# A change to a kernel

A Trainium2 kernel in raw Bass for eight cores. Each change is traced through the code before it is run; then its result is given, and at the end why.

## The inputs

From the reference program:

~~~python
D_MODEL = 1024
BATCH = 8
SEQ = 4096
DEPTH = 1
HEAD_DIM = 64
MIX_WIDTH = D_MODEL
ATTN_WIDTH = MIX_WIDTH // 2
SGU_WIDTH = MIX_WIDTH - ATTN_WIDTH
N_Q_HEADS = ATTN_WIDTH // HEAD_DIM
N_KV_HEADS = 2
Q_PER_KV = N_Q_HEADS // N_KV_HEADS
KV_WIDTH = N_KV_HEADS * HEAD_DIM
N_SGU_HEADS = 8
SGU_HEAD_DIM = SGU_WIDTH // N_SGU_HEADS
WINDOW = 128
BLOCK = 128
CHUNK = 128
NORM_EPS = 1e-5
NEG_INF = -1e30
SPLIT_SIZES = (ATTN_WIDTH, KV_WIDTH, KV_WIDTH, ATTN_WIDTH, SGU_WIDTH, SGU_WIDTH, SGU_WIDTH)
IN_WIDTH = sum(SPLIT_SIZES)
kernel_name = "hybrid_swa_sink_gmlp_parallel_heads"
def setup_inputs(seed: int = 0) -> dict:
    key = jax.random.key(seed)
    ks = jax.random.split(key, 12)
    f32 = jnp.float32
    x = jax.random.normal(ks[0], (BATCH, SEQ, D_MODEL), f32)
    norm_g = 1.0 + 0.02 * jax.random.normal(ks[1], (DEPTH, D_MODEL), f32)
    w_in = jax.random.normal(ks[2], (DEPTH, D_MODEL, IN_WIDTH), f32) * D_MODEL ** -0.5
    b_in = 0.02 * jax.random.normal(ks[3], (DEPTH, IN_WIDTH), f32)
    attn_sinks = 0.5 * jax.random.normal(ks[4], (DEPTH, N_Q_HEADS), f32)
    sgu_ln_g = 1.0 + 0.02 * jax.random.normal(ks[5], (DEPTH, SGU_WIDTH), f32)
    sgu_ln_b = 0.02 * jax.random.normal(ks[6], (DEPTH, SGU_WIDTH), f32)
    sgu_w = jax.random.normal(ks[7], (DEPTH, N_SGU_HEADS, CHUNK, CHUNK), f32) * CHUNK ** -0.5
    sgu_b = 1.0 + 0.02 * jax.random.normal(ks[8], (DEPTH, N_SGU_HEADS, CHUNK), f32)
    w_out = jax.random.normal(ks[9], (DEPTH, MIX_WIDTH, D_MODEL), f32) * MIX_WIDTH ** -0.5
    b_out = 0.02 * jax.random.normal(ks[10], (DEPTH, D_MODEL), f32)
    final_norm_g = 1.0 + 0.02 * jax.random.normal(ks[11], (D_MODEL,), f32)
    return {"x": x, "norm_g": norm_g, "w_in": w_in, "b_in": b_in,
            "attn_sinks": attn_sinks, "sgu_ln_g": sgu_ln_g, "sgu_ln_b": sgu_ln_b,
            "sgu_w": sgu_w, "sgu_b": sgu_b, "w_out": w_out, "b_out": b_out,
            "final_norm_g": final_norm_g}
~~~

## The kernel

This version passes the check below. Parts that the changes do not touch are left out, as marked.

~~~python
from contextlib import ExitStack
import numpy as np
import ml_dtypes
import concourse.bass as bass
import concourse.mybir as mybir
from concourse.bass_utils import run_bass_kernel_spmd
F32 = mybir.dt.float32
BF16 = mybir.dt.bfloat16
AF = mybir.ActivationFunctionType
ALU = mybir.AluOpType
D = 1024
T = 4096
NCORES = 8
NT = T // 128
NS = T // 512
INW = 2816
EPS = 1e-5
NCB = 22
# ... lines 19 to 25 stand in the diff
LAT_PE = 0.18
LAT_DMA = 1.6
DMA_US_PER_KB = 1.024 / 310.0
TABLE_US = 1.5
MODE_US = 0.10
class Bank:
    def __init__(self, cls, size=1):
        self.cls, self.size = cls, size
        self.at = None
        self.users = []
# ... lines 36 to 42 stand in the diff
        self.final = False
class Graph:
    def __init__(self):
        self.ops = []
# ... lines 47 to 54 stand in the diff
            if k in self.lw:
                deps[id(self.lw[k])] = self.lw[k]
        for k in writes:
            if k in self.lw:
                deps[id(self.lw[k])] = self.lw[k]
            for r in self.rd.get(k, ()):
                deps[id(r)] = r
        for b in uses:
            w = b.users[0]
            deps[id(w)] = w
        o.deps = list(deps.values())
        o.after = tuple(after)
        o.alloc, o.uses = tuple(alloc), tuple(uses)
        for b in o.alloc:
            b.users.append(o)
        for b in o.uses:
            b.users.append(o)
        o.prio, o.phase, o.gate, o.mode, o.dsem, o.kb = prio, phase, gate, mode, dsem, kb
        o.n = len(self.ops)
        o.final = final
        for k in reads:
            self.rd.setdefault(k, []).append(o)
        for k in writes:
            self.lw[k] = o
            self.rd[k] = []
        self.ops.append(o)
        return o
# ... lines 82 to 87 stand in the diff
        ops = self.g.ops
        for o in ops:
            o.left = len(o.deps) + len(o.after)
            for d in o.deps + list(o.after):
                d.outs.append(o)
            for b in o.uses:
                b.left += 1
        free = {e: 0.0 for e in self.ENGS}
# ... lines 96 to 98 left out
        for o in ops:
            if o.phase is not None:
                phase_left[o.phase] = phase_left.get(o.phase, 0) + 1
        phases = sorted(phase_left)
        cur = [0]
        bank_t = [0.0] * 8
        bank_owner = [None] * 8
        bank_last = [[] for _ in range(8)]
# ... lines 107 to 112 stand in the diff
                e = d.eng
                lat = 0.0 if (e == "pe" and "pe" in o.alts) else LAT_PE if e == "pe" else LAT
                t = max(t, d.fin + lat)
            o.nready = t
            for e in o.alts:
                avail[e].append(o)
        def pick_banks(o):
            t, got, taken = 0.0, [], set()
            for b in o.alloc:
# ... lines 122 to 134 stand in the diff
                    return None
                got.append((b, best[1]))
                taken.update(range(best[1], best[1] + b.size))
                t = max(t, best[2])
# ... lines 139 to 143 left out
        while done < len(ops):
            best = None
            cp = phases[cur[0]] if cur[0] < len(phases) else 1 << 30
            for e in self.ENGS:
                eb = None
                for o in avail[e]:
                    if o.phase is not None and o.phase > cp:
                        continue
                    if o.gate is not None and o.gate > cp:
                        nxt = phases[cur[0] + 1] if cur[0] + 1 < len(phases) else None
                        if not (o.gate == nxt and phase_left[cp] <= 1):
                            continue
                    banks = None
                    est = max(free[e], o.nready)
                    if o.alloc:
                        r = pick_banks(o)
# ... lines 160 to 165 stand in the diff
                            continue
                    key = (est, o.prio, o.n)
                    if eb is None or key[0] < eb[0][0] - 0.02 or (key[0] < eb[0][0] + 0.02 and key[1:] < eb[0][1:]):
                        eb = (key, o, e, banks)
                if eb is not None and (best is None or eb[0][0] < best[0][0]):
                    best = eb
            if best is None:
                raise RuntimeError("scheduler stuck at %d of %d" % (done, len(ops)))
            (est, _, _), o, e, banks = best
            cost, fn = o.alts[e]
            for x in o.alts:
                avail[x].remove(o)
            if e == "pe":
                if mode[0] != o.mode:
                    cost += MODE_US
# ... lines 181 to 186 stand in the diff
                o.fin = dma_free[0] + LAT_DMA
            else:
                o.fin = est + cost
            order[e].append(o)
            if banks:
                for b, i in banks:
                    b.at = i
                    used[b.cls] += b.size
                    for c in range(i, i + b.size):
                        bank_owner[c] = b
# ... lines 197 to 207 left out
            if o.phase is not None:
                phase_left[o.phase] -= 1
                while cur[0] < len(phases) and phase_left[phases[cur[0]]] == 0:
                    cur[0] += 1
                    if cur[0] < len(phases):
                        w = Op()
                        w.alts, w.deps, w.alloc, w.uses, w.dsem, w.phase = {}, [self.warmed], (), (), None, None
# ... lines 215 to 225 left out
def emit(nc, order, eng_sem):
    dcount = {}
    merged = {"pe": order["pe"], "act": order["act"], "dve": order["dve"], "pool": order["pool"], "sp": order["sp"]}
    for e, ops in merged.items():
        k = 0
        for o in ops:
            if o.dsem is not None:
                dcount[id(o.dsem)] = dcount.get(id(o.dsem), 0) + 16
                o.dval = dcount[id(o.dsem)]
# ... lines 235 to 237 left out
    def program(e):
        seen = {}
        items = []
        for o in merged[e]:
            need = {}
            for d in o.deps:
                if d.eng == "pe" and e == "pe":
                    continue
                sem, val = (d.dsem, d.dval) if d.dsem is not None else (eng_sem[d.eng], d.index)
                if seen.get(id(sem), 0) >= val:
                    continue
                if need.get(id(sem), (None, 0))[1] < val:
                    need[id(sem)] = (sem, val)
            for sem, val in need.values():
                seen[id(sem)] = val
            inc = (o.dsem, 16) if o.dsem is not None else (eng_sem[e], 1)
# ... lines 254 to 257 left out
    for e in merged:
        for o in merged[e]:
            if o.final:
                finals[id(o.dsem)] = (o.dsem, max(o.dval, finals.get(id(o.dsem), (None, 0))[1]))
    def run(engine, items):
        for fn, waits, inc in items:
            for sem, val in waits:
                engine.wait_ge(sem, val)
            fn(engine).then_inc(inc[0], inc[1])
    def sync(e):
        run(e, progs["sp"])
        for sem, val in finals.values():
            e.wait_ge(sem, val)
# ... lines 271 to 276 left out
def build_program():
# ... lines 278 to 289 left out
    gf_d = din("gf_bc", [128, D])
    out_d = nc.dram_tensor("out", [T, D], F32, kind="ExternalOutput").ap()
    with ExitStack() as es:
        def sb(name, shape, dt):
            return es.enter_context(nc.sbuf_tensor(name, list(shape), dt))
        def sem(name):
            return es.enter_context(nc.semaphore(name))
        w_fm = sb("w_fm", [128, 17, 8, 128], BF16)
        w_vs = sb("w_vs", [128, 8, 512], BF16)
        w_v = sb("w_v", [128, 8, 128], BF16)
# ... lines 300 to 306 stand in the diff
        v_r = sb("v_r", [128, 12, 128], BF16)
        zaT = sb("zaT", [128, 4, 512], BF16)
        uT = sb("uT", [128, 4, 512], BF16)
# ... lines 310 to 316 stand in the diff
        junk = sb("junk", [128, D], BF16)
        ones64 = sb("ones64", [128, 64], BF16)
        esink = sb("esink", [128, 4], F32)
        bvs = sb("bvs_sb", [128, 512], F32)
        WT = sb("WT_bf", [128, 8, 128], BF16)
        Cmat = sb("Cmat", [128, 4, 128], F32)
        pa = sb("pack_a_sb", [128, PA_W], F32)
        pb = sb("pack_b_sb", [128, PB_W], F32)
        gcol, bias_fm = pa[:, PA_G:PA_G + 8], pa[:, PA_BIAS:PA_BIAS + 17]
# ... lines 326 to 332 stand in the diff
        dmy = sb("dmy", [128, 2], F32)
        st_ss = sb("st_ss", [128, 2, 4], F32)
        st_ms = sb("st_ms", [128, 2, 4], F32)
        st_rs = sb("st_rs", [128, 2, 4], F32)
        st_bn = sb("st_bn", [128, 3, 6], F32)
        st_mv = sb("st_mv", [128, 3, 2], F32)
        st_ve = sb("st_ve", [128, 3], F32)
        st_lr = sb("st_lr", [128, 3], F32)
# ... lines 341 to 356 stand in the diff
            s = sem(f"d_c{len(d_once)}")
            d_once.append(s)
            G.op(eng, lambda e: e.dma_start(out=dst, in_=src), writes=[key] if isinstance(key, str) else key, cost=0.5,
                 dsem=s, kb=kb, prio=prio, after=after)
        def warm(func):
            return lambda e: e.activation(out=dmy[:, 1:2], in_=dmy[:, 0:1], func=func)
        def load_xa(st, tt):
            after = [w_op[13 + 2 * tt]] if st == 1 else ()
            G.op("sp", lambda e: e.dma_start(out=xa[:, tt, :], in_=x_d[(4 * st + tt) * 128:(4 * st + tt + 1) * 128, :]),
                 writes=[("xa", tt)], cost=0.5, dsem=d_xa[tt], kb=512, prio=st - 1.5 + 0.01 * tt, after=after)
        for tt in range(4):
# ... lines 368 to 375 left out
        def load_w(cb):
            i = cb % 8
            if i < 4:
                stage, key, s = xe[:, i, :], [("xe", i, 0), ("xe", i, 1)], d_xe[i]
            else:
                stage, key, s = mix32[:, (i - 4) * D:(i - 3) * D], [("mst", i - 4)], d_st[i - 4]
            o = G.op("sp", lambda e: e.dma_start(out=stage, in_=win_d[cb]), writes=key, cost=0.5, dsem=s, kb=512,
                     prio=-1.4 + 0.01 * cb, after=[w_op[cb - 1]] if cb else ())
            w_op[cb] = o
            if cb in FM:
                dst = w_fm[:, FM.index(cb), :, :]
            elif cb == CB_V:
                dst = w_v[:]
            else:
                dst = w_vs[:, :, (cb - CB_VS) * 128:(cb - CB_VS + 1) * 128]
# ... lines 391 to 397 stand in the diff
                 reads=[("xa", tt)], writes=["junk", ("ss", par, tt)], cost=1.25, prio=(st - 1.0 if st > 1 else -2.0) + 0.01 * tt + 0.05)
        def rstd_x(st, tts):
            par = st % 2
            a, b = tts[0], tts[-1] + 1
            G.op("pool", lambda e: e.tensor_scalar(out=st_ms[:, par, a:b], in0=st_ss[:, par, a:b], scalar1=1.0 / D, scalar2=EPS,
                                                   op0=ALU.mult, op1=ALU.add),
                 reads=[("ss", par, t) for t in tts], writes=[("ms", par, t) for t in tts], cost=0.19, prio=st - 1.0 if st > 1 else -2.0)
            G.op("pool", lambda e: e.tensor_tensor(out=st_rs[:, par, a:b], in0=st_ms[:, par, a:b], in1=nh[:, 0:b - a], op=ALU.pow),
# ... lines 406 to 427 stand in the diff
            G.op({"dve": (0.68, lambda e: e.tensor_copy(out=out, in_=ps())), "act": (1.06, lambda e: e.activation(out=out, in_=ps(), func=AF.Copy))},
                 None, uses=[h], writes=[("xT", xb, tt)], prio=st - 0.79 + 0.04 * tt)
        def fm_group(st, cb, dst, key, func, prio):
            h = Bank("P")
            xb = st % 2
            def mm(e):
                for k in range(8):
                    ins = e.matmul(bank(h), lhsT=w_fm[:, FM.index(cb), k, :], rhs=xT[:, xb, k, :], start=(k == 0), stop=(k == 7))
                return ins
            ph = None if func is None else 3 * st + (PH_GELU if func == AF.Gelu else PH_SILU)
            G.op("pe", mm, reads=[("xT", xb, t) for t in range(4)] + [("w", cb)], cost=1.73, alloc=[h], prio=prio, mode="full", gate=ph)
            bias = bias_fm[:, FM.index(cb):FM.index(cb) + 1]
            if func is None:
                G.op({"dve": (0.745, lambda e: e.tensor_scalar(out=dst, in0=bank(h), scalar1=bias, scalar2=None, op0=ALU.add)),
                      "act": (0.69, lambda e: e.activation(out=dst, in_=bank(h), func=AF.Identity, bias=bias))},
                     None, uses=[h], reads=["c_biasfm"], writes=[key], prio=prio)
# ... lines 444 to 446 left out
        def qkv(st):
            qb, ks = st % 2, (st % 3) * 4
            v0 = st - 1.0
            for c in range(4):
                fm_group(st, CB_Q + c, qT[:, qb, c, :], ("qT", qb, c), None, v0 + 0.02 + 0.06 * c)
            fm_group(st, CB_K, kT[:, ks:ks + 4, :].rearrange("p a b -> p (a b)"), ("kT", st % 3), None, v0 + 0.26)
            h = Bank("P")
            xb = st % 2
            def mmv(e):
                for tt in range(4):
                    for k in range(8):
                        ins = e.matmul(bank(h)[:, tt * 128:(tt + 1) * 128], lhsT=xT[:, xb, k, tt * 128:(tt + 1) * 128],
# ... lines 459 to 467 stand in the diff
                    for tt in range(4):
                        for k in range(8):
                            ins = e.matmul(bank(hs[tt])[:, c * 128:(c + 1) * 128], lhsT=xT[:, 0, k, tt * 128:(tt + 1) * 128],
                                           rhs=w_vs[:, k, c * 128:(c + 1) * 128], start=(k == 0), stop=(k == 7))
                    return ins
                G.op("pe", mmvs, reads=[("xT", 0, t) for t in range(4)] + [("w", CB_VS + c)],
                     writes=[("vs0", t) for t in range(4)], cost=1.8, alloc=hs if c == 0 else (),
                     uses=() if c == 0 else hs, prio=-0.38 + 0.02 * c, mode="full")
        def vs_tile(st, tt, h=None):
            xb, vb = st % 2, (4 * st + tt) % 3
            v0 = st - 0.38 + 0.02 * tt
            if h is None:
                h = Bank("P")
                def mmvs(e):
                    for k in range(8):
                        ins = e.matmul(bank(h), lhsT=xT[:, xb, k, tt * 128:(tt + 1) * 128], rhs=w_vs[:, k, :], start=(k == 0),
                                       stop=(k == 7))
                    return ins
                G.op("pe", mmvs, reads=[("xT", xb, tt)] + [("w", CB_VS + c) for c in range(4)], cost=1.73,
                     alloc=[h], prio=v0, mode="full")
            G.op("dve", lambda e: e.tensor_tensor(out=vs_f[:, vb, :], in0=bank(h), in1=bvs[:], op=ALU.add), uses=[h],
                 reads=([("vs0", tt)] if st == 0 else []) + ["c_bvs"], writes=[("vs_f", vb)], cost=0.68, prio=v0 - 0.3)
            G.op("act", lambda e: e.activation(out=vs_f[:, vb, :], in_=vs_f[:, vb, :], func=AF.Gelu), writes=[("vs_f", vb)],
                 cost=0.6, prio=v0 - 0.3, phase=3 * st + PH_GELU)
            G.op("dve", lambda e: e.bn_stats(out=st_bn[:, vb, :], in_=vs_f[:, vb, :]), reads=[("vs_f", vb)], writes=[("bn", vb)],
                 cost=0.69, prio=v0)
            G.op("dve", lambda e: e.bn_aggr(out=st_mv[:, vb, :], in_=st_bn[:, vb, :]), reads=[("bn", vb)], writes=[("mv", vb)],
                 cost=0.18, prio=v0)
            G.op("pool", lambda e: e.tensor_scalar(out=st_ve[:, vb:vb + 1], in0=st_mv[:, vb, 1:2], scalar1=1.0, scalar2=EPS,
                                                   op0=ALU.mult, op1=ALU.add),
                 reads=[("mv", vb)], writes=[("ve", vb)], cost=0.19, prio=v0)
            G.op("pool", lambda e: e.tensor_tensor(out=st_lr[:, vb:vb + 1], in0=st_ve[:, vb:vb + 1], in1=nh[:, 0:1], op=ALU.pow),
# ... lines 500 to 506 stand in the diff
            hs = [Bank("P") if st == 0 else None for _ in range(4)]
            if st == 0:
                vs_first(hs)
            for tt in range(4):
# ... lines 511 to 516 left out
        def mix_part(st):
            mb = st % 2
            for jj in range(4):
                h = Bank("P")
                def mmg(e, jj=jj, h=h):
                    for pc in range(4):
                        for hh in range(2):
                            hd = 2 * jj + hh
                            ins = e.matmul(bank(h)[hh * 64:(hh + 1) * 64, pc * 128:(pc + 1) * 128],
                                           lhsT=vln[:, pc, hd * 64:(hd + 1) * 64], rhs=WT[:, hd, :], start=True, stop=True)
                    return ins
                v0 = st - 0.12 + 0.01 * jj
                G.op("pe", mmg, reads=[("vln", pc) for pc in range(4)] + ["WT"], cost=0.45, alloc=[h], prio=v0 - 5, mode="col")
                sb_ = jj % 2
                G.op("pool", lambda e, jj=jj: e.tensor_tensor(out=uT[:, jj, :], in0=uT[:, jj, :], in1=zsT[:, jj, :], op=ALU.mult),
                     reads=[("uT", jj), ("zsT", jj)], writes=[("uT", jj)], cost=1.27, prio=v0)
                G.op("dve", lambda e, jj=jj, h=h, sb_=sb_: e.scalar_tensor_tensor(
                    out=sgt[:, sb_, :].rearrange("p (c t) -> p c t", c=4), in0=bank(h).rearrange("p (c t) -> p c t", c=4),
# ... lines 535 to 612 stand in the diff
            v0 = st + 1.0 + 0.12 * tt
            if st == NS - 1:
                v0 = st + 0.3 + 0.1 * tt
            for hf in range(2):
                h = Bank("P")
                def mmo(e, hf=hf, h=h):
                    for ec in range(8):
                        ins = e.matmul(bank(h), lhsT=mixT[:, mb, ec, tt * 128:(tt + 1) * 128], rhs=w_out[:, ec, hf * 512:(hf + 1) * 512],
                                       start=(ec == 0), stop=(ec == 7))
                    return ins
                G.op("pe", mmo, reads=[("mixA", mb, tt)] + [("mixS", mb, jj) for jj in range(4)] + [("w_out", k) for k in range(8)],
                     cost=1.73, alloc=[h], prio=v0 + 0.05 * hf, mode="full")
                G.op("dve", lambda e, hf=hf, h=h: e.tensor_tensor(out=xe[:, s, hf * 512:(hf + 1) * 512], in0=bank(h),
                                                                  in1=xe[:, s, hf * 512:(hf + 1) * 512], op=ALU.add),
                     uses=[h], writes=[("xe", s, hf)], cost=0.68, prio=v0 - 0.5)
            G.op("act", lambda e: e.activation(out=junk[:], in_=xe[:, s, :], func=AF.Square, accum_out=st_fs[:, s:s + 1]),
                 reads=[("xe", s, 0), ("xe", s, 1)], writes=["junk", ("fs", s)], cost=1.25, prio=v0)
            G.op("pool", lambda e: e.tensor_scalar(out=st_fm[:, s:s + 1], in0=st_fs[:, s:s + 1], scalar1=1.0 / D, scalar2=EPS,
                                                   op0=ALU.mult, op1=ALU.add), reads=[("fs", s)], writes=[("fm", s)], cost=0.19, prio=v0)
            G.op("pool", lambda e: e.tensor_tensor(out=st_fr[:, s:s + 1], in0=st_fm[:, s:s + 1], in1=nh[:, 0:1], op=ALU.pow),
# ... lines 633 to 639 stand in the diff
            stage_w = LR[:].rearrange("p a (h t) -> p (a h) t", t=128)
            load_const([("LR", 0), ("LR", 1)], stage_w, wT_d, eng="sp", kb=512, prio=-0.95, after=[w_op[21]])
# ... lines 642 to 651 stand in the diff
                    for hh in range(2):
                        ins = e.matmul(bank(h)[hh * 64:(hh + 1) * 64, jj * 128:(jj + 1) * 128], lhsT=ones64[:, :], rhs=WT[:, 2 * jj + hh, :],
                                       start=True, stop=True)
                return ins
            G.op("pe", cmat_mm, reads=["ones64", "WT"], alloc=[h], cost=0.6, prio=-0.3, mode="col")
            def cm(e):
                for jj in range(4):
                    ins = e.scalar_tensor_tensor(out=Cmat[:, jj, :], in0=bank(h)[:, jj * 128:(jj + 1) * 128], scalar=lnb[:, jj:jj + 1],
                                                 in1=Cmat[:, jj, :], op0=ALU.mult, op1=ALU.add)
                return ins
# ... lines 662 to 664 left out
        def load_w_out():
            wout_v = wout_d.rearrange("(k p) c -> k p c", p=128)
            for k in range(8):
                G.op("pool", lambda e, k=k: e.dma_start(out=w_out[:, k, :], in_=wout_v[k]), reads=[("w", 21)], writes=[("w_out", k)],
                     dsem=d_wo[k], kb=512, cost=0.6, prio=-0.1)
        for cb in range(NCB):
            load_w(cb)
        for tt in range(4):
# ... lines 673 to 682 left out
        for st in range(NS):
# ... lines 684 to 704 left out
        for tt in range(4):
# ... lines 706 to 713 left out
def _host_layout(inp):
# ... lines 715 to 720 left out
    b_p = b_in[cols].reshape(NCB, 128)
    rows = np.concatenate([hp, np.arange(512, 1024)])
    f32 = np.float32
    shared = {
        "w_in": w_p,
        "w_out": w_out[rows, :],
        "bvs_bc": np.broadcast_to(b_p[CB_VS:CB_VS + 4].reshape(1, 512), (128, 512)),
        "sgu_wT": np.asarray(inp["sgu_w"])[0].transpose(2, 0, 1),
        "bsB": np.repeat(np.asarray(inp["sgu_b"])[0].reshape(4, 2, 1, 128), 64, axis=2).reshape(4, 128, 128).transpose(1, 0, 2),
        "bout_bc": np.broadcast_to(np.asarray(inp["b_out"])[0], (128, D)),
        "gf_bc": np.broadcast_to(np.asarray(inp["final_norm_g"]), (128, D)),
    }
# ... lines 733 to 744 stand in the diff
    x = np.asarray(inputs["x"], dtype=np.float32)
    shared = _host_layout(inputs)
    if "nc" not in _NC_CACHE:
        _NC_CACHE["nc"] = build_program()
    nc = _NC_CACHE["nc"]
    in_maps = []
    for c in range(NCORES):
        m = dict(shared)
        m["x"] = np.ascontiguousarray(x[c])
# ... lines 754 to 757 left out
~~~

## The check

Each version is built for the chip and then run in the instruction-level simulator with its race detector on. The run must end, and the outputs must be finite and agree with the reference within bounds. A version can fail by a data race, a semaphore race, a deadlock, NaN or inf, wrong values, a read of memory that it has not written, or a refusal by the build. The simulator fills memory that was never written with NaN and refuses most reads of bytes that still belong to an earlier tile.

## Change 1, to the kernel above

~~~diff
--- before.py
+++ after.py
@@ -19,7 +19,7 @@
 CB_Q, CB_K, CB_V, CB_U, CB_VS, CB_ZS, CB_ZA = 0, 4, 5, 6, 10, 14, 18
 FM = [0, 1, 2, 3, 4, 6, 7, 8, 9, 14, 15, 16, 17, 18, 19, 20, 21]
 PA_G, PA_BIAS, PA_ID, PA_W = 0, 8, 25, 89
-PB_SINK, PB_LNB, PB_LNG, PB_BV, PB_MP, PB_MC, PB_W = 0, 4, 8, 12, 140, 204, 268
+PB_SINK, PB_LNB, PB_LNG, PB_BV, PB_MZ, PB_MT, PB_MC, PB_W = 0, 4, 8, 12, 140, 204, 236, 300
 PH_GELU, PH_SILU, PH_EXP = 0, 1, 2
 PH_FUNC = (AF.Gelu, AF.Silu, AF.Exp)
 LAT = 0.10
@@ -36,7 +36,7 @@
         self.left = 0
 class Op:
     __slots__ = ("alts", "deps", "alloc", "uses", "prio", "phase", "gate", "mode", "dsem", "kb", "n", "left", "outs",
-                 "eng", "fn", "fin", "index", "dval", "nready", "final", "after")
+                 "eng", "fn", "fin", "index", "dval", "nready", "final", "after", "port")
     def __init__(self):
         self.outs = []
         self.fin = None
@@ -47,8 +47,9 @@
         self.lw = {}
         self.rd = {}
     def op(self, eng, fn, reads=(), writes=(), cost=0.1, prio=0.0, alloc=(), uses=(), phase=None, gate=None, mode=None,
-           dsem=None, kb=0, final=False, after=()):
+           dsem=None, kb=0, final=False, after=(), port=False):
         o = Op()
+        o.port = port
         o.alts = eng if isinstance(eng, dict) else {eng: (cost, fn)}
         deps = {}
         for k in reads:
@@ -82,6 +83,7 @@
 class Scheduler:
     ENGS = ("pe", "act", "dve", "pool", "sp")
     CAPS = {"S": 4, "V": 2, "P": 4}
+    PLACES = {"S": (0,), "V": (4, 6), "P": (6, 7, 5, 4)}
     def __init__(self, graph, warm, warmed):
         self.g, self.warm, self.warmed = graph, warm, warmed
     def run(self):
@@ -107,6 +109,7 @@
         used = {c: 0 for c in self.CAPS}
         dma_free = [0.0]
         mode = [None]
+        port = [0.0]
         def now_ready(o):
             t = 0.0
             for d in o.deps:
@@ -122,13 +125,12 @@
                 if used[b.cls] + b.size + sum(x.size for x, _ in got if x.cls == b.cls) > self.CAPS[b.cls]:
                     return None
                 best = None
-                for i in range(0, 8, b.size):
+                for pref, i in enumerate(self.PLACES[b.cls]):
                     cells = range(i, i + b.size)
                     if any(bank_owner[c] is not None or c in taken for c in cells):
                         continue
                     ti = max(bank_t[c] for c in cells)
-                    mate = bank_owner[i ^ 1] is None and (i ^ 1) not in taken
-                    key = (max(ti, free["pe"]), mate, ti)
+                    key = (max(ti, free["pe"]), pref)
                     if best is None or key < best[0]:
                         best = (key, i, ti)
                 if best is None:
@@ -160,6 +162,8 @@
                         if r is None:
                             continue
                         est, banks = max(est, r[0]), r[1]
+                    if e == "pool" and o.dsem is None and o.alts[e][0] > 0.3 or e == "dve" and o.port:
+                        est = max(est, port[0])
                     if len(o.alts) > 1:
                         mine = est + o.alts[e][0]
                         if any(max(free[x], o.nready) + c < mine - 1e-9 for x, (c, _) in o.alts.items() if x != e):
@@ -181,6 +185,8 @@
                 mode[0] = o.mode
             o.eng, o.fn = e, fn
             free[e] = est + cost
+            if e == "pool" and o.dsem is None and cost > 0.3 or e == "dve" and o.port:
+                port[0] = est + cost
             if o.dsem is not None:
                 start = max(dma_free[0], est + cost + 0.5)
                 dma_free[0] = start + o.kb * DMA_US_PER_KB
@@ -300,7 +306,7 @@
         w_out = sb("w_out_bf", [128, 8, D], BF16)
         xa = sb("xa", [128, 4, D], F32)
         xe = sb("xe", [128, 4, D], F32)
-        xn = sb("xn", [128, 3, D], BF16)
+        xn = sb("xn", [128, 4, D], BF16)
         xT = sb("xT", [128, 2, 8, 512], BF16)
         qT = sb("qT", [128, 2, 4, 512], BF16)
         kT = sb("kT", [128, 12, 128], BF16)
@@ -310,7 +316,8 @@
         zsT = sb("zsT", [128, 4, 512], BF16)
         vs_f = sb("vs_f", [128, 3, 512], F32)
         vln = sb("vln", [128, 4, 512], BF16)
-        PT = sb("PT", [128, 2, 2, 1024], BF16)
+        PT = sb("PT", [128, 2, 2, 768], BF16)
+        msk = sb("msk", [128, 2, 768], BF16)
         LR = sb("LR", [128, 2, 512], F32)
         mixT = sb("mixT", [128, 2, 8, 512], BF16)
         sgt = sb("sgt", [128, 2, 512], F32)
@@ -326,7 +333,7 @@
         ident = pa[:, PA_ID:PA_W].bitcast(BF16)
         lnb, lng = pb[:, PB_LNB:PB_LNB + 4], pb[:, PB_LNG:PB_LNG + 4]
         bv_bc = pb[:, PB_BV:PB_BV + 128]
-        mask = [pb[:, PB_MP:PB_MC].bitcast(BF16), pb[:, PB_MC:PB_W].bitcast(BF16)]
+        mz, mt, mc = (pb[:, a:b].bitcast(BF16) for a, b in ((PB_MZ, PB_MT), (PB_MT, PB_MC), (PB_MC, PB_W)))
         bout = sb("bout_sb", [128, D], F32)
         gf = sb("gf_sb", [128, D], F32)
         nh = sb("neghalf", [128, 4], F32)
@@ -341,16 +348,18 @@
         st_fs = sb("st_fs", [128, 4], F32)
         st_fm = sb("st_fm", [128, 4], F32)
         st_fr = sb("st_fr", [128, 4], F32)
-        pp = [es.enter_context(nc.psum_tensor(f"pp{i}", [128, 2, 512], F32)) for i in range(4)]
+        pp = es.enter_context(nc.psum_tensor("pp", [128, 8, 512], F32))
         def bank(h):
-            return pp[h.at // 2][:, h.at % 2, :]
-        def bank2(h):
-            return pp[h.at // 2][:].rearrange("p a b -> p (a b)")
+            return pp[:, h.at, :]
+        def banks(h):
+            return pp[:, h.at:h.at + h.size, :]
         eng_sem = {e: sem("s_" + e) for e in ("pe", "act", "dve", "pool")}
         d_xa = [sem(f"d_xa{i}") for i in range(4)]
         d_xe = [sem(f"d_xe{i}") for i in range(4)]
         d_st = [sem(f"d_st{i}") for i in range(4)]
         d_wo = [sem(f"d_wo{i}") for i in range(8)]
+        d_ac = [sem(f"d_ac{i}") for i in range(4)]
+        d_tr = [sem(f"d_tr{i}") for i in range(4)]
         G = Graph()
         d_once = []
         def load_const(key, dst, src, eng="act", kb=64, prio=0.0, after=()):
@@ -391,7 +400,7 @@
             src = stage.rearrange("p (k c) -> p k c", k=8)
             gb = gcol.unsqueeze(2).to_broadcast([128, 8, 128])
             fn = lambda e: e.tensor_tensor(out=dst, in0=src, in1=gb, op=ALU.mult)
-            G.op({"dve": (1.22, fn), "pool": (2.6, fn)}, None, reads=key + ["c_gcol"], writes=[("w", cb)], prio=-1.0 + 0.01 * cb)
+            G.op({"dve": (1.22, fn), "pool": (2.6, fn)}, None, reads=key + ["c_gcol"], writes=[("w", cb)], prio=-1.0 + 0.01 * cb, port=True)
         def square_x(st, tt):
             par = st % 2
             G.op("act", lambda e: e.activation(out=junk[:], in_=xa[:, tt, :], func=AF.Square, accum_out=st_ss[:, par, tt:tt + 1]),
@@ -406,22 +415,26 @@
                  reads=[("ms", par, t) for t in tts] + ["nh"], writes=[("rs", par, t) for t in tts], cost=0.57, prio=st - 1.0 if st > 1 else -2.0)
         def scale_x(st, tt):
             par = st % 2
-            fa = lambda e: e.activation(out=xn[:, tt % 3, :], in_=xa[:, tt, :], func=AF.Copy, scale=st_rs[:, par, tt:tt + 1])
-            fd = lambda e: e.tensor_scalar(out=xn[:, tt % 3, :], in0=xa[:, tt, :], scalar1=st_rs[:, par, tt:tt + 1], scalar2=None,
+            fa = lambda e: e.activation(out=xn[:, tt % 4, :], in_=xa[:, tt, :], func=AF.Copy, scale=st_rs[:, par, tt:tt + 1])
+            fd = lambda e: e.tensor_scalar(out=xn[:, tt % 4, :], in0=xa[:, tt, :], scalar1=st_rs[:, par, tt:tt + 1], scalar2=None,
                                            op0=ALU.mult)
-            G.op({"act": (1.16, fa), "dve": (0.85, fd)}, None, reads=[("xa", tt), ("rs", par, tt)], writes=[("xn", tt % 3)],
-                 prio=(st - 0.9 if st > 1 else -2.0) + 0.01 * tt)
+            G.op({"act": (1.16, fa), "dve": (0.75, fd)}, None, reads=[("xa", tt), ("rs", par, tt)], writes=[("xn", tt % 4)],
+                 prio=(st - 0.9 if st > 1 else -2.0) + 0.01 * tt, port=True)
             if st + 1 < NS:
                 load_xa(st + 1, tt)
         def transpose_x(st, tt):
+            xb = st % 2
+            if st > 1:
+                G.op("sp", lambda e: e.dma_start_transpose(out=xT[:, xb, :, tt * 128:(tt + 1) * 128], in_=xn[:, tt % 4, :]),
+                     reads=[("xn", tt % 4)], writes=[("xT", xb, tt)], cost=0.5, dsem=d_tr[tt], kb=400, prio=st - 0.8 + 0.04 * tt)
+                return
             h = Bank("P")
-            xb = st % 2
             def tr(e):
                 pt = bank(h).bitcast(BF16).rearrange("p (c t) -> p c t", c=8)
                 for c in range(8):
-                    ins = e.transpose(pt[:, c, :], xn[:, tt % 3, c * 128:(c + 1) * 128], ident)
+                    ins = e.transpose(pt[:, c, :], xn[:, tt % 4, c * 128:(c + 1) * 128], ident)
                 return ins
-            G.op("pe", tr, reads=[("xn", tt % 3), "c_ident"], cost=0.47, alloc=[h], prio=st - 0.8 + 0.04 * tt, mode="full")
+            G.op("pe", tr, reads=[("xn", tt % 4), "c_ident"], cost=0.47, alloc=[h], prio=st - 0.8 + 0.04 * tt, mode="full")
             out = xT[:, xb, :, tt * 128:(tt + 1) * 128]
             def ps(h=h):
                 return bank(h).bitcast(BF16).rearrange("p (c t) -> p c t", c=8)
@@ -459,9 +472,18 @@
                                        rhs=w_v[:, k, :], start=(k == 0), stop=(k == 7))
                 return ins
             G.op("pe", mmv, reads=[("xT", xb, t) for t in range(4)] + [("w", CB_V)], cost=1.79, alloc=[h], prio=v0 + 0.3, mode="full")
-            G.op("dve", lambda e: e.tensor_tensor(out=v_r[:, ks:ks + 4, :], in0=bank(h).rearrange("p (a c) -> p a c", a=4),
-                                                  in1=bv_bc.unsqueeze(1).to_broadcast([128, 4, 128]), op=ALU.add),
-                 uses=[h], reads=["c_bv"], writes=[("v", st % 3)], cost=0.68, prio=v0 + 0.3)
+            def vsrc(lo, a, b):
+                return bank(h).rearrange("p (a c) -> p a c", a=4)[lo:lo + 64, a:b, :]
+            def vop(lo, a, b, slot):
+                G.op("dve", lambda e: e.tensor_tensor(out=v_r[lo:lo + 64, slot:slot + b - a, :], in0=vsrc(lo, a, b),
+                                                      in1=bv_bc[lo:lo + 64].unsqueeze(1).to_broadcast([64, b - a, 128]), op=ALU.add),
+                     uses=[h], reads=["c_bv"], writes=[("v", lo, slot + i) for i in range(b - a)], cost=0.15 + 0.134 * (b - a), prio=v0 + 0.3)
+            vop(0, 0, 4, ks)
+            if ks + 5 <= 12:
+                vop(64, 0, 4, ks + 1)
+            else:
+                vop(64, 0, 3, ks + 1)
+                vop(64, 3, 4, 0)
         def vs_first(hs):
             for c in range(4):
                 def mmvs(e, c=c):
@@ -500,7 +522,7 @@
                  reads=[("ve", vb), "nh"], writes=[("lr", vb)], cost=0.57, prio=v0)
             G.op("dve", lambda e: e.tensor_scalar(out=vln[:, tt, :], in0=vs_f[:, vb, :], scalar1=st_mv[:, vb, 0:1],
                                                   scalar2=st_lr[:, vb:vb + 1], op0=ALU.subtract, op1=ALU.mult),
-                 reads=[("vs_f", vb), ("mv", vb), ("lr", vb)], writes=[("vln", tt)], cost=0.55, prio=v0 + 0.1)
+                 reads=[("vs_f", vb), ("mv", vb), ("lr", vb)], writes=[("vln", tt)], cost=0.55, prio=v0 + 0.1, port=True)
         def gelu_part(st):
             for c in range(4):
                 fm_group(st, CB_U + c, uT[:, c, :], ("uT", c), AF.Gelu, st - 0.46 + 0.02 * c)
@@ -535,78 +557,101 @@
                     scalar=lng[:, jj:jj + 1], in1=Cmat[:, jj, :].unsqueeze(1).to_broadcast([128, 4, 128]), op0=ALU.mult, op1=ALU.add),
                     uses=[h], reads=["c_lng", ("Cmat", jj)], writes=[("sgt", sb_)], cost=0.745, prio=v0 - 0.5)
                 fn = lambda e, jj=jj, sb_=sb_: e.tensor_tensor(out=mixT[:, mb, 4 + jj, :], in0=sgt[:, sb_, :], in1=uT[:, jj, :], op=ALU.mult)
-                G.op({"dve": (1.085, fn), "pool": (1.3, fn)}, None, reads=[("sgt", sb_), ("uT", jj)],
-                     writes=[("mixS", mb, jj), ("mst", 2 * mb), ("mst", 2 * mb + 1)], prio=v0)
+                G.op({"dve": (0.70, fn), "pool": (1.16, fn)}, None, reads=[("sgt", sb_), ("uT", jj)],
+                     writes=[("mixS", mb, jj), ("mst", 2 * mb), ("mst", 2 * mb + 1)], prio=v0, port=True)
         def attention(st, j):
             n = 4 * st + j
             qb, mb = st % 2, st % 2
             ph = 3 * st + PH_EXP
             v0 = st + 0.1 * j
-            kbs = [1] if n == 0 else [0, 1]
             p2 = n % 2
-            for kb in kbs:
-                h = Bank("S", 2)
-                kn = n - 1 + kb
-                kslot = (kn // 4 % 3) * 4 + kn % 4
-                def mms(e, h=h, kslot=kslot):
+            first = n == 0
+            s0, s1, s2 = ((n - 1) % 12, n % 12, (n + 1) % 12)
+            S = Bank("S", 4)
+            def mms(e):
+                sv = banks(S)
+                for q0, cs in ((0, (0, 3)), (1, (3, 4))):
                     for g in range(2):
-                        ins = e.matmul(bank2(h)[:, g * 512:(g + 1) * 512], lhsT=kT[g * 64:(g + 1) * 64, kslot, :],
-                                       rhs=qT[g * 64:(g + 1) * 64, qb, :, j * 128:(j + 1) * 128], start=True, stop=True)
-                    return ins
-                G.op("pe", mms, reads=[("qT", qb, c) for c in range(4)] + [("kT", kn // 4 % 3)], cost=0.25, alloc=[h],
-                     prio=v0 - 10, mode="row", gate=ph)
-                G.op("act", lambda e, h=h, kb=kb: e.activation(out=PT[:, p2, kb, :], in_=bank2(h), func=AF.Exp, scale=0.125),
-                     uses=[h], writes=[("PT", p2, kb)], cost=1.04, prio=v0 - 0.5, phase=ph)
-                def aff(e, kb=kb):
-                    v = PT[:, p2, kb, :].rearrange("p (c q) -> p c q", c=8)
-                    if kb == 0:
-                        return e.affine_select(out=v, in_=v, pattern=[[0, 8], [-1, 128]], compare_op=ALU.is_ge, fill=0.0, base=-1,
-                                               channel_multiplier=1)
-                    return e.affine_select(out=v, in_=v, pattern=[[0, 8], [1, 128]], compare_op=ALU.is_ge, fill=0.0, base=0,
-                                           channel_multiplier=-1)
-                def mul(e, kb=kb):
-                    v = PT[:, p2, kb, :].rearrange("p (c q) -> p c q", c=8)
-                    return e.tensor_tensor(out=v, in0=v, in1=mask[kb].unsqueeze(1).to_broadcast([128, 8, 128]), op=ALU.mult)
-                G.op({"dve": (0.75, mul), "pool": (1.25, aff)}, None, reads=[("PT", p2, kb), "c_mask"], writes=[("PT", p2, kb)],
-                     prio=v0 - 0.5)
-            hn, hd = Bank("V"), Bank("V")
+                        gs = slice(g * 64, (g + 1) * 64)
+                        for r, slot in ((0, s1), (1, s0)):
+                            if first and r == 1:
+                                continue
+                            ins = e.matmul(sv[r * 64:(r + 1) * 64, 2 * g + q0, 0:128 * (cs[1] - cs[0])], lhsT=kT[gs, slot, r * 64:(r + 1) * 64],
+                                           rhs=qT[gs, qb, cs[0]:cs[1], j * 128:(j + 1) * 128], start=True, stop=True)
+                for g in range(2):
+                    gs = slice(g * 64, (g + 1) * 64)
+                    for r, slot in ((0, s0), (1, s1)):
+                        if first and r == 0:
+                            continue
+                        ins = e.matmul(sv[r * 64:(r + 1) * 64, 2 * g + 1, 128:384], lhsT=kT[gs, slot, r * 64:(r + 1) * 64],
+                                       rhs=qT[gs, qb, :, j * 128 + r * 64:j * 128 + r * 64 + 64], start=True, stop=True)
+                return ins
+            G.op("pe", mms, reads=[("qT", qb, c) for c in range(4)] + [("kT", (n - 1) // 4 % 3), ("kT", n // 4 % 3)], cost=0.45, alloc=[S],
+                 prio=v0 - 10, mode="quad", gate=ph)
+            if first:
+                def ex(e):
+                    e.activation(out=PT[0:64, p2, :, 0:384], in_=banks(S)[0:64, 0::2, 0:384], func=AF.Exp, scale=0.125)
+                    e.activation(out=PT[0:64, p2, :, 384:512], in_=banks(S)[0:64, 1::2, 0:128], func=AF.Exp, scale=0.125)
+                    return e.activation(out=PT[64:128, p2, :, 512:768], in_=banks(S)[64:128, 1::2, 128:384], func=AF.Exp, scale=0.125)
+                def mk(e):
+                    e.tensor_tensor(out=PT[0:64, p2, :, 0:512], in0=PT[0:64, p2, :, 0:512], in1=msk[0:64, :, 0:512], op=ALU.mult)
+                    return e.tensor_tensor(out=PT[64:128, p2, :, 512:768], in0=PT[64:128, p2, :, 512:768], in1=msk[64:128, :, 512:768], op=ALU.mult)
+            else:
+                def ex(e):
+                    return e.activation(out=PT[:, p2, :, :].rearrange("p g (b c) -> p (g b) c", b=2), in_=banks(S)[:, :, 0:384], func=AF.Exp, scale=0.125)
+                def mk(e):
+                    return e.tensor_tensor(out=PT[:, p2, :, :], in0=PT[:, p2, :, :], in1=msk[:], op=ALU.mult)
+            G.op("act", ex, uses=[S], writes=[("PT", p2)], cost=2.0 if first else 1.47, prio=v0 - 0.5, phase=ph)
+            G.op("dve", mk, reads=["msk"], writes=[("PT", p2)], cost=0.96, prio=v0 - 0.5, port=True)
+            V = Bank("V", 2)
             def mmpv(e):
-                for g in range(2):
-                    for i, kb in enumerate(kbs):
-                        kn = n - 1 + kb
-                        e.matmul(bank(hn)[g * 64:(g + 1) * 64, :], lhsT=v_r[:, (kn // 4 % 3) * 4 + kn % 4, g * 64:(g + 1) * 64],
-                                 rhs=PT[:, p2, kb, g * 512:(g + 1) * 512], start=(i == 0), stop=(i == len(kbs) - 1))
-                for g in range(2):
-                    for i, kb in enumerate(kbs):
-                        ins = e.matmul(bank(hd)[g * 64:(g + 1) * 64, :], lhsT=ones64[:, :], rhs=PT[:, p2, kb, g * 512:(g + 1) * 512],
-                                       start=(i == 0), stop=(i == len(kbs) - 1))
+                vb = banks(V)
+                kr = slice(0, 64) if first else slice(0, 128)
+                for half in range(2):
+                    hs_ = slice(half * 64, half * 64 + 64)
+                    for lhs, c0, st_ in ((v_r, 0, True), (None, 256, False)):
+                        for g in range(2):
+                            rhs = PT[kr, p2, g, 0:512].rearrange("p (c q) -> p c q", c=4)[:, :, hs_]
+                            lhsT = ones64[kr, :] if lhs is None else v_r[kr, s1, g * 64:(g + 1) * 64]
+                            ins = e.matmul(vb[g * 64:(g + 1) * 64, half, c0:c0 + 256], lhsT=lhsT, rhs=rhs, start=st_,
+                                           stop=first and half == 0, skip_group_check=True)
+                for lhs, c0 in ((v_r, 0), (None, 256)):
+                    for half, slot in ((0, s0), (1, s2)):
+                        if first and half == 0:
+                            continue
+                        hr = slice(half * 64, half * 64 + 64)
+                        for g in range(2):
+                            lhsT = ones64[hr, :] if lhs is None else v_r[hr, slot, g * 64:(g + 1) * 64]
+                            ins = e.matmul(vb[g * 64:(g + 1) * 64, half, c0:c0 + 256], lhsT=lhsT,
+                                           rhs=PT[hr, p2, g, 512:768], start=False, stop=True, skip_group_check=True)
                 return ins
-            G.op("pe", mmpv, reads=[("PT", p2, kb) for kb in kbs] + [("v", (n - 1 + kb) // 4 % 3) for kb in kbs] + ["ones64"],
-                 cost=0.95, alloc=[hn, hd], prio=v0 - 11, mode="col")
+            vkeys = [("v", 0, s1), ("v", 64, s2)] + ([] if first else [("v", 64, s1), ("v", 0, s0)])
+            G.op("pe", mmpv, reads=[("PT", p2)] + vkeys + ["ones64"],
+                 cost=0.80, alloc=[V], prio=v0 - 11, mode="col")
             lb = n % 2
             def lnop(e):
                 for c in range(4):
-                    ins = e.activation(out=LR[:, lb, c * 128:(c + 1) * 128], in_=bank(hd)[:, c * 128:(c + 1) * 128], func=AF.Ln,
-                                       bias=esink[:, c:c + 1])
+                    ins = e.activation(out=LR[:, lb, c * 128:(c + 1) * 128].rearrange("p (h q) -> p h q", h=2),
+                                       in_=banks(V)[:, :, 256 + c * 64:320 + c * 64], func=AF.Ln, bias=esink[:, c:c + 1])
                 return ins
-            G.op("act", lnop, uses=[hd], reads=["esink"], writes=[("LR", lb)], cost=1.35, prio=v0 - 0.6, phase=ph)
+            G.op("act", lnop, uses=[V], reads=["esink"], writes=[("LR", lb)], cost=1.25, prio=v0 - 0.6, phase=ph)
             G.op("act", lambda e: e.activation(out=LR[:, lb, :], in_=LR[:, lb, :], func=AF.Exp, scale=-1.0), reads=[("LR", lb)],
                  writes=[("LR", lb)], cost=0.63, prio=v0 - 0.6, phase=ph)
             G.op("pool", lambda e: e.tensor_tensor(out=LR[:, lb, :].rearrange("p (c q) -> p c q", c=4),
                                                    in0=LR[:, lb, :].rearrange("p (c q) -> p c q", c=4),
                                                    in1=zaT[:, :, j * 128:(j + 1) * 128], op=ALU.mult),
                  reads=[("LR", lb)] + [("zaT", c) for c in range(4)], writes=[("LR", lb)], cost=1.15, prio=v0 - 0.5)
-            G.op("dve", lambda e: e.tensor_tensor(out=mixT[:, mb, 0:4, j * 128:(j + 1) * 128],
-                                                  in0=bank(hn).rearrange("p (c q) -> p c q", c=4),
-                                                  in1=LR[:, lb, :].rearrange("p (c q) -> p c q", c=4), op=ALU.mult),
-                 uses=[hn], reads=[("LR", lb)], writes=[("mixA", mb, j), ("mst", 2 * mb), ("mst", 2 * mb + 1)], cost=0.69, prio=v0 - 0.6)
+            G.op("dve", lambda e: e.tensor_tensor(out=mixT[:, mb, 0:4, j * 128:(j + 1) * 128].rearrange("p c (h q) -> p c h q", h=2),
+                                                  in0=banks(V)[:, :, 0:256].rearrange("p h (c q) -> p c h q", c=4),
+                                                  in1=LR[:, lb, :].rearrange("p (c h q) -> p c h q", c=4, h=2), op=ALU.mult),
+                 uses=[V], reads=[("LR", lb)], writes=[("mixA", mb, j), ("mst", 2 * mb), ("mst", 2 * mb + 1)], cost=0.69, prio=v0 - 0.6)
         def load_xe(n):
             s = n % 4
             st = n // 4
             G.op("sp", lambda e: e.dma_start(out=xe[:, s, :], in_=x_d[n * 128:(n + 1) * 128, :]), writes=[("xe", s, 0), ("xe", s, 1)],
                  cost=0.5, dsem=d_xe[s], kb=512, prio=st + 0.2 + 0.1 * s)
-            G.op("pool", lambda e: e.tensor_tensor(out=xe[:, s, :], in0=xe[:, s, :], in1=bout[:], op=ALU.add),
-                 reads=["c_bout"], writes=[("xe", s, 0), ("xe", s, 1)], cost=2.6, prio=st + 0.6 + 0.1 * s)
+            G.op("pool", lambda e: e.dma_start(out=xe[:, s, :], in_=bout[:], accum_op=ALU.add), reads=["c_bout"],
+                 writes=[("xe", s, 0), ("xe", s, 1)], cost=0.8, dsem=d_ac[s], kb=700, prio=st + 0.4 + 0.1 * s)
         def out_tile(n):
             st, tt, s = n // 4, n % 4, n % 4
             mb = st % 2
@@ -633,7 +678,7 @@
                  reads=[("fm", s), "nh"], writes=[("fr", s)], cost=0.57, prio=v0)
             G.op("dve", lambda e: e.scalar_tensor_tensor(out=xe[:, s, :], in0=xe[:, s, :], scalar=st_fr[:, s:s + 1], in1=gf[:],
                                                          op0=ALU.mult, op1=ALU.mult),
-                 reads=[("fr", s), "c_gf"], writes=[("xe", s, 0), ("xe", s, 1)], cost=1.39, prio=v0)
+                 reads=[("fr", s), "c_gf"], writes=[("xe", s, 0), ("xe", s, 1)], cost=1.29, prio=v0, port=True)
             G.op("sp", lambda e: e.dma_start(out=out_d[n * 128:(n + 1) * 128, :], in_=xe[:, s, :]),
                  reads=[("xe", s, 0), ("xe", s, 1)], cost=0.5, dsem=d_xe[s], kb=512, prio=v0, final=True)
         def setup_late():
@@ -642,10 +687,17 @@
             load_const(["c_sink", "c_lnb", "c_lng", "c_bv", "c_mask"], pb[:], pb_d, eng="sp", kb=134, prio=-1.4 + 0.055)
             load_const("c_bvs", bvs[:], bvs_d, eng="sp", kb=256, prio=-1.4 + 0.125)
             load_const("c_bsB", Cmat[:], bsB_d, eng="sp", kb=256, prio=-0.94, after=[w_op[21]])
-            G.op("dve", lambda e: e.tensor_tensor(out=WT[:], in0=stage_w, in1=mask[1].unsqueeze(1).to_broadcast([128, 8, 128]), op=ALU.mult),
+            G.op("dve", lambda e: e.tensor_tensor(out=WT[:], in0=stage_w, in1=mc.unsqueeze(1).to_broadcast([128, 8, 128]), op=ALU.mult),
                  reads=[("LR", 0), ("LR", 1), "c_mask"], writes=["WT"], cost=1.2, prio=-0.3)
             G.op("act", lambda e: e.activation(out=esink[:], in_=pb[:, PB_SINK:PB_SINK + 4], func=AF.Exp), reads=["c_sink"], writes=["esink"], cost=0.25,
                  prio=0, phase=PH_EXP)
+            for g in range(2):
+                G.op("dve", lambda e, g=g: e.tensor_copy(out=msk[:, g, 0:512].rearrange("p (c q) -> p c q", c=4),
+                                                         in_=mz.unsqueeze(1).to_broadcast([128, 4, 128])),
+                     reads=["c_mask"], writes=["msk"], cost=0.4, prio=-0.3, port=True)
+                G.op("dve", lambda e, g=g: e.tensor_copy(out=msk[:, g, 512:768].rearrange("p (c q) -> p c q", c=4),
+                                                         in_=mt.unsqueeze(1).to_broadcast([128, 4, 64])),
+                     reads=["c_mask"], writes=["msk"], cost=0.3, prio=-0.3, port=True)
             h = Bank("P")
             def cmat_mm(e):
                 for jj in range(4):
@@ -733,12 +785,14 @@
     def words(m):
         return np.ascontiguousarray(m.astype(ml_dtypes.bfloat16)).view(f32)
     eye, mC = np.eye(128, dtype=f32), np.triu(np.ones((128, 128), f32))
+    mZ = np.concatenate([mC[:64], 1.0 - mC[64:]], axis=0)
+    mT = np.concatenate([1.0 - mC[:64, :64], mC[64:, 64:]], axis=0)
     gcol = np.asarray(inp["norm_g"])[0].reshape(8, 128).T
     sinks = np.repeat(np.asarray(inp["attn_sinks"])[0].reshape(2, 1, 4), 64, axis=1).reshape(128, 4)
     lnb = np.asarray(inp["sgu_ln_b"])[0].reshape(4, 128).T
     lng = np.asarray(inp["sgu_ln_g"])[0].reshape(4, 128).T
     shared["pack_a"] = np.concatenate([gcol, b_p[FM].T, words(eye)], axis=1)
-    shared["pack_b"] = np.concatenate([sinks, lnb, lng, np.broadcast_to(b_p[CB_V], (128, 128)), words(1.0 - mC), words(mC)], axis=1)
+    shared["pack_b"] = np.concatenate([sinks, lnb, lng, np.broadcast_to(b_p[CB_V], (128, 128)), words(mZ), words(mT), words(mC)], axis=1)
     return {k: np.ascontiguousarray(v, dtype=f32) for k, v in shared.items()}
 _NC_CACHE = {}
 def kernel(**inputs):
~~~

### Trace

1. The hunks, in order.
- `PB_*`: masks MZ 140:204, MT 204:236, MC 236:300 words.
- `Op.port`, `port[0]`, `port=True`, new costs: modelled timing only.
- `PLACES`, `pick_banks`: S at bank 0 (size 4), V at 4 or 6 (size 2), P at 6, 7, 5, 4.
- `xn` 4 slots; `PT` [128,2,2,768]; new `msk` [128,2,768]; `mz`, `mt`, `mc`.
- `pp` one [128,8,512] tensor; `banks(h)`; semaphores `d_ac`, `d_tr`.
- `scale_x`, `transpose_x`: slot `tt % 4`; a DMA transpose on SP for `st > 1`.
- `vop`: upper half of V moved one slot on; keys `("v", lo, slot)`.
- `attention`: new `mms`, `ex`, `mk`, `mmpv`, `lnop`, final multiply.
- `load_xe`: bias add becomes an accumulating DMA on Pool.
- `setup_late`, host: `msk` built; `mZ`, `mT` packed.

2. SBUF per partition, in bytes: w_fm 34816, w_vs 8192, w_v 2048, w_out/xa/xe/xT/mixT 5×16384, xn/qT 2×8192, kT/v_r/msk 3×3072, zaT/uT/zsT/vln/LR/sgt/bout/gf 8×4096, vs_f/PT 2×6144, junk/bvs/WT/Cmat 4×2048, pa 356, pb 1200, ones64 128, small tensors 304. The sum is 207812 against about 208 KiB usable, so about 5,000 remain. The definition of `mix32` is left out.

3. Pack widths: `mZ` 128 bf16 = 64 words, `mT` 32, `mC` 64; 140+160 = 300 = `PB_W`. Mask content: `mZ` rows 0–63 are `mC` (current keys, q ≥ k), rows 64–127 are `1 - mC` (previous keys, k > q). `mT` rows 0–63 are previous lower keys against queries 0–63, rows 64–127 current upper keys against queries 64–127. Lower keys of the previous tile never reach queries 64–127, and upper current keys never reach queries 0–63, so the four pieces cover the window. `mk` has `reads=["msk"]`, ordered after the last of four copies chained by `writes=["msk"]`; the call site of `setup_late` is left out.

4. The V ring. st=0: lower slots 0–3, upper 1–4. st=1: lower 4–7, upper 5–8. st=2: `ks + 5 = 13`, so upper 9–11 and then slot 0. Tile m's upper half lies in slot (m+1)%12. For n=5: s0=4, s1=5, s2=6. `v_r[0:128, 5]` holds tile 5 lower and tile 4 upper, matching `(0, s1), (1, s0)` of `kT` in `mms`. The tail takes lower slot 4 (tile 4) and upper slot 6 (tile 5), matching `(0, s0), (1, s1)`. n=11: s2=0, filled by `vop(64, 3, 4, 0)`. n=31: s1=7, s2=8, from st=7 with ks=4. n=0 reads only lower slot 0 and upper slot 1. `vkeys` names all four pieces, and `qkv(st+1)` writes upper ks+5..ks+8, clear of ks..ks+4.

5. `mms`. Operands start at partition `g*64`, so g picks the row tile; outputs go to banks `2g` and `2g+1`. Can two row tiles meet in one bank? Row tile 0 writes banks 0–1 and row tile 64 writes banks 2–3. They stay apart. Widths 384, 128 and 256 at 128:384 fit one bank each, and every matmul is a single `start=True` group. `ex` reads 0:384 of four banks, giving per g heads 0–2, head 3, then the tail: 768 columns, the layout of `msk`. For n=0 the three activations read exactly the regions written (partitions 0–63 of 0:384 and 0:128, partitions 64–127 of 128:384).

6. `mmpv`, written-bits. Per `half`, the `v_r` matmuls with `start=True` clear bank `half` on the quadrants of g. The `ones64` matmuls at 256:512 have `start=False`; by the Trainium skill, "PSUM — Partial Sum Buffer", they find the bits clear and overwrite. The tail matmuls find bits set and add. No later `start=True` falls on the bank, so the sums are right.

7. `mmpv`, row tiles, n ≥ 1. The first loop uses all 128 rows. The tail uses `hr` 0:64 into bank 0 and 64:128 into bank 1 of V, one row tile per bank. The 128-row matmuls before them belong to another tile shape, which the measured collision does not cover.

8. `mmpv`, row tiles, n=0. Here `kr = slice(0, 64)`. The issue order is:
- half 0: four matmuls, rows 0–63, bank 0;
- half 1: four matmuls, rows 0–63, bank 1, ending with `ones64[0:64]` into 256:512 for g=0 and g=1;
- tail: `if first and half == 0: continue` skips bank 0, so the next instruction has `lhsT=v_r[64:128, 1, 0:64]`, `rhs=PT[64:128, 0, 0, 512:768]`, output partitions 0–63 of bank 1.

Both sets are 64×64 tiles, one at row 0 and one at row 64, and both write bank 1 on the same quadrants; the tail also adds onto the very columns the first set wrote. Is anything between them? They sit inside one `fn`; `run` places waits only before `fn` and an increment only on its last instruction. The Trainium skill, "TensorE: Matmul & The Clock Gate", states that matmuls start and end in program order but that different row tiles overlap, starting about 4 ns apart. The PSUM page cited in step 6 leaves synchronising row tiles on one bank to software and reports a collision for two such writes into one bank and quadrant. `skip_group_check=True` adds no ordering. This is an unordered pair of PSUM writes, present on every schedule at tile 0.

9. V readers. `lnop` on ACT reads 256:512 and the DVE multiply reads 0:256 of the same two banks. The multiply has `reads=[("LR", lb)]`, last written by the Pool op, which follows the Exp, which follows `lnop`. That chain separates the engines. The index order c, h, q agrees across `LR`, `mixT` and the bank view. The waits on bank reuse lie in lines left out.

10. The accumulating DMA is issued from Pool, which the Trainium skill, "DMA: Bandwidth & Descriptors", requires for accumulation. `writes=[("xe", s, 0), ("xe", s, 1)]` makes it wait for the load on `d_xe[s]`, and the DVE adds wait on `d_ac[s]` at 16, 32, … 128. Each later use follows the store and reload of slot s, so one DMA is in flight per semaphore.

11. The DMA transposes all issue from SP: one stream, bf16, SBUF destination, rows at multiples of 256 bytes within `xT`. `d_tr[tt]` rises 16 to 96 over st=2..7; the next `scale_x` on `("xn", tt % 4)` waits for the previous transpose. How the builder maps [128,1024] onto [128,8,128] is not printed.

12. Bank pressure: V and P now share banks 4–7; `vs_first` takes all four before any V exists. Whether held P banks can starve V depends on the emission loop, which is left out.

13. Weighing. Steps 11 and 12 rest on unprinted behaviour and remain only possible. Values, space, coverage and semaphores close. The fault in step 8 is certain in the printed code and arrives at the first attention tile, before any DMA transpose result is used. The doubt is whether the detector reports same-engine row-tile overlap; if not, the version would probably pass. The forecast is a PSUM bank conflict in `mmpv` at n=0.

Verdict before the run: it fails with a data race (chance of passing: 37 in 100).

### Result

The version failed with a data race.

~~~text
PsumBankConflict: PSUM bank conflict (core 0): PE WRITE(pp) and the earlier PE WRITE(pp) both use PSUM bank 5, partitions 0-31, and nothing orders them: the earlier instruction is PE instruction #457 and engine PE is only synchronized with PE instructions through #422. PSUM collision: two Tensor Engine matmuls from different row tiles (stationary operands at SBUF partitions 0 and 64, tiling mode 64x64) write the same PSUM bank quadrant (partitions 0-63 and 0-63) without ordering. The PE array runs different row tiles of one tiling mode concurrently; on trn2 this is NRT error 1004 (PSUM_COLLISION) at 4 or more fp32 columns per matmul and silently wrong sums at 1-2 columns.
Prior Instruction I-549 :  PE Matmult out=[dt.float32@pp_set+2816:[[4096, 64], [1, 256]]] in=[dt.bfloat16@PT_set+64:[[3072, 64], [128, 4], [1, 64]], dt.bfloat16@ones64_set:[[64, 64], [1, 64]]] start_tensor_calc=False stop_tensor_calc=False tile_size=(64, 64) tile_position=(0, 0) 
Current Instruction I-551 :  PE Matmult out=[dt.float32@pp_set+2560:[[4096, 64], [1, 256]]] in=[dt.bfloat16@PT_set+197120:[[3072, 64], [1, 256]], dt.bfloat16@v_r_set+98432:[[1536, 64], [1, 64]]] start_tensor_calc=False stop_tensor_calc=True tile_size=(64, 64) tile_position=(64, 0) 
~~~

## Trying a fix

Step 8 found it: bank 5 is the second bank of `V`. I-549 is the `ones64[0:64]` matmul for half 1 and g=0, at row 0; I-551 is the tail `v_r[64:128, 1]` matmul, at row 64. The repair must keep those two row tiles of one mode off this bank or order them.

~~~diff
--- before.py
+++ after.py
@@ -595,4 +595,5 @@
                     return e.activation(out=PT[64:128, p2, :, 512:768], in_=banks(S)[64:128, 1::2, 128:384], func=AF.Exp, scale=0.125)
                 def mk(e):
+                    e.tensor_scalar(out=PT[0:64, p2, :, 512:768], in0=msk[0:64, :, 512:768], scalar1=0.0, scalar2=None, op0=ALU.mult)
                     e.tensor_tensor(out=PT[0:64, p2, :, 0:512], in0=PT[0:64, p2, :, 0:512], in1=msk[0:64, :, 0:512], op=ALU.mult)
                     return e.tensor_tensor(out=PT[64:128, p2, :, 512:768], in0=PT[64:128, p2, :, 512:768], in1=msk[64:128, :, 512:768], op=ALU.mult)
@@ -620,5 +621,5 @@
                         if first and half == 0:
                             continue
-                        hr = slice(half * 64, half * 64 + 64)
+                        hr = slice(0, 128) if first else slice(half * 64, half * 64 + 64)
                         for g in range(2):
                             lhsT = ones64[hr, :] if lhs is None else v_r[hr, slot, g * 64:(g + 1) * 64]
@@ -626,5 +627,5 @@
                                            rhs=PT[hr, p2, g, 512:768], start=False, stop=True, skip_group_check=True)
                 return ins
-            vkeys = [("v", 0, s1), ("v", 64, s2)] + ([] if first else [("v", 64, s1), ("v", 0, s0)])
+            vkeys = [("v", 0, s1), ("v", 64, s2)] + ([("v", 0, s2)] if first else [("v", 64, s1), ("v", 0, s0)])
             G.op("pe", mmpv, reads=[("PT", p2)] + vkeys + ["ones64"],
                  cost=0.80, alloc=[V], prio=v0 - 11, mode="col")
~~~

At n=0 the tail becomes a 128-row matmul, another tiling mode than the 64x64 ones before it. Rows 0–63 of its `PT` columns are zeroed from finite `msk`, and `v_r[0:64, 1]` holds finite tile 1 values, so they add zero. No space or semaphore is added. The main risks are a detector that also rejects a change of mode on one bank, which n ≥ 1 makes too, and faults hidden in the DMA transposes or bank allocation. Chance of passing: 69 in 100.

The patched version passed the check.

The pass confirms that the 128-row tail removes the same-mode pair at n=0; the patched version was not run on a chip. The patch cures the fault, giving up only the half-height tail at tile 0. At n ≥ 1 the change of mode runs the other way: there 128 rows come first, here 64. The added `("v", 0, s2)` brings no new order, since one `vop` writes it with `("v", 0, s1)`. `mms` needs no such mend.

## Why change 1 failed

The rule, stated alike by the message and the Trainium skill, "PSUM — Partial Sum Buffer": two matmuls from different row tiles of one tiling mode must not write one bank quadrant unordered.

Before the change, `kbs = [1] if n == 0` dropped a whole block of keys, and each matmul of `mmpv` kept all 128 rows, so no second row tile existed to overlap.

On a chip the run would go wrong too: the skill page gives error 1004 for such a pair from 4 fp32 columns per matmul, and these have 256.

The trace in hindsight. Step 8 decided it. The result settles the doubt of step 13: the detector reports row-tile overlap on one engine. The patched version keeps the DMA transposes, `PLACES` and the accumulating DMA, so steps 10 to 12 close in the simulator only. Step 7 rested on a case that the measurement does not cover, a 128-row matmul followed by a 64-row tile on one bank; the simulator accepts it, and the reverse order of the patched version as well, and the chip is not run. Steps 2, 3, 9, 11 and 12 rested partly on left-out lines or unprinted builder behaviour.

To carry over. List the start partition, tile shape and output bank of each matmul, for the general case and again for each boundary case that shortens the contraction rows or skips part of a loop. Check that two row tiles of one tiling mode never write one bank quadrant with nothing to order them.
